# A change to a kernel

A Trainium2 kernel in raw Bass. Each change is traced through the code before it is run; then its result is given, and at the end why.

## The inputs

From the reference program:

~~~python
D_MODEL = 1024
BATCH = 1
SEQ = 256
DEPTH = 1
GRID_W = 64
CTX_LEN = 256
N_MIXERS = 2
A_HEADS = 4
A_DK = 128
A_DV = 256
N_DIR = 2
CHUNK = 64
D_FF = 2816
EPS = 1e-6
A_PROJ = 2 * A_HEADS * A_DK + A_HEADS * A_DV + D_MODEL + 2 * N_DIR * A_HEADS
N_A = sum(1 for i in range(DEPTH) if i % N_MIXERS == 0)
N_B = DEPTH - N_A
DEPTH_2 = 2
N_A_LAYERS = DEPTH_2 // 2
N_B_LAYERS = DEPTH_2 - N_A_LAYERS
N_SUBLAYERS = 3
GLA_HEADS = 4
GLA_DK = D_MODEL // 2 // GLA_HEADS
GLA_DV = D_MODEL // GLA_HEADS
GLA_GATE_RANK = 16
GLA_TAU = 16.0
GLA_CHUNK = 64
MLA_HEADS = 8
QK_NOPE = 128
QK_ROPE = 64
V_HEAD = 128
KV_LORA = 256
Q_LORA = 384
ROPE_THETA = 10000.0
Q_BLOCK = 128
MAX_POS_OFFSET = 1024
_drawn_inputs = setup_inputs
def setup_inputs(seed=0):
    out = dict(first_inputs(seed))
    for name, value in second_inputs(seed + 1).items():
        if name != "x":
            out[name + "_2"] = value
    return out
def setup_inputs(seed=0):
    import zlib
    import numpy as np
    out = dict(_drawn_inputs(seed))
    spreads = {}
    factors = {'g_ffn': 3.145,
     'a_head_gain': 5.197,
     'f_b_conv': 8.0,
     'kv_cond_b_2': 8.0,
     'mla_g_q_2': 3.983}
    for name, (base, spread) in spreads.items():
        noise = np.random.default_rng([zlib.crc32(name.encode()), seed]).standard_normal(out[name].shape)
        drawn = base * np.exp(spread * noise) if base else spread * noise
        out[name] = __import__('jax').numpy.asarray(drawn.astype(out[name].dtype))
    for name, factor in factors.items():
        out[name] = (out[name] * factor).astype(out[name].dtype)
    return out
~~~

## The kernel

This version passes the check below. Parts that the changes do not touch are left out, as marked.

~~~python
import concourse.bass as bass
from concourse import mybir
from contextlib import ExitStack
import numpy as np
D, SEQ, FF = 1024, 256, 2816
P = 128
DT = D // P
FT = FF // P
HEADS, DK, DV, CHUNK = 4, 128, 256, 64
MLA_HEADS, ROPE, Q_LORA = 8, 64, 384
EPS = 1e-6
TILES = 16
# ... lines 13 to 27 left out
N_MOD = 208
# ... lines 29 to 32 left out
STAGES = ["lstm", "f0", "f1", "gla", "f2", "f3", "mla", "f4"]
# ... lines 34 to 48 left out
N_COLS = _at
# ... lines 50 to 56 left out
def build(nc, w_stream, m_stream, w_gup, xT, ctxT, c_cols, c_row, c2_row, cols_d, const_d,
# ... lines 58 to 62 left out
    with ctx:
        def sb(name, shape, dt=f32):
            return ctx.enter_context(nc.sbuf_tensor(name, shape, dt))
        sems = {}
        def sem(name):
            if name not in sems:
                sems[name] = ctx.enter_context(nc.semaphore(name))
            return sems[name]
# ... lines 71 to 78 left out
        con = sb("con", [P, N_CONST])
        cb = sb("cb", [P, D])
        T = sb("T", [P, 4, SEQ])
        TX = T[:].rearrange("p a (b c) -> p (a b) c", b=2)
        SGC = sb("SGC", [P, 4, SEQ])
        SG, CG = SGC[:, 0:3], SGC[:, 3]
        TW = SGC[:].rearrange("p (a b) c -> p a (b c)", a=2)
        rd = sb("rd", [P, 2, SEQ])
        lnt = sb("lnt", [P, SEQ])
        rstd = sb("rstd", [P, 2, SEQ])
        junk = rstd[:].rearrange("p a b -> p (a b)")
        arena = sb("arena", [P, 68 * 256])
        base = nc.sbuf_base - 68 * 1024
        uc = sb("uc", [P, 6, 36])
        den = sb("den", [P, 2 * HEADS, 2])
        yr = sb("yr", [P, 2 * HEADS, 3])
        ss = sb("ss", [P, len(ROW_NORMS), 2])
        uu = sb("uu", [P, len(ROW_NORMS)])
        rl = sb("rl", [P, len(ROW_NORMS)])
        rr = sb("rr", [P, len(ROW_NORMS)])
        cols = sb("cols", [P, N_COLS])
        mod = sb("mod", [P, N_MOD])
        modc = sb("modc", [P, FIRST_MODS])
# ... lines 102 to 107 stand in the diff
        c4 = at("c4", 0, [P, DT, P], f32r)
        mrow = at("mrow", 4, [4, FIRST_MODS * P])
# ... lines 110 to 113 left out
        gfin = at("gfin", 56, [P, D])
# ... lines 115 to 120 left out
        ANG = at("ANG", 52, [P, 4, SEQ])
# ... lines 122 to 126 left out
        Q = at("Q", 24, [P, HEADS, SEQ])
        K = at("K", 28, [P, HEADS, 2 * SEQ])
        V = at("V", 36, [P, 4, HEADS, DV + 1])
        GQ = at("GQ", 0, [P, HEADS, SEQ])
# ... lines 131 to 167 left out
        banks = ctx.enter_context(nc.psum_tensor("bank", [P, 8, 512], f32))
        bank = [banks[:, b] for b in range(8)]
        block = ctx.enter_context(nc.Block())
        def col(name, j=0, n=None):
            a, w = COL[name]
            return cols[:, a + j:a + j + (n or 1)]
# ... lines 174 to 176 left out
        ident, ones = cst("ident"), cst("ones")
        cb2, crow = cst("sel"), cst("madd")
# ... lines 179 to 211 left out
        def act_first_half(act, c):
# ... lines 213 to 218 left out
            nc.scalar.activation(w_hi(c, 0, HALF), raw[:, c % RAW_SLOTS, 0:HALF], ACT.Copy).then_inc(s_hih, 1)
        def act_second_half(act, c):
            act.wait_ge(s_raw[c % RAW_SLOTS], 16 * (c // RAW_SLOTS + 1))
            nc.scalar.activation(w_hi(c, HALF, CW), raw[:, c % RAW_SLOTS, HALF:], ACT.Copy).then_inc(s_hi, 1)
# ... lines 223 to 231 left out
        def act_split(act, c):
# ... lines 233 to 237 left out
            nc.scalar.activation(w_hi(c, 0, CW), raw[:, c % RAW_SLOTS], ACT.Copy).then_inc(s_hi, 1)
# ... lines 239 to 386 left out
        def act_squares(act, n, src, wait=None, table=True):
            if table:
                act.preload_act_table_set(LN_EXP)
            for j in range(NORMS[n]):
# ... lines 391 to 394 left out
                nc.scalar.activation(sq(n)[:, j], src(j), ACT.Square).then_inc(s_sq, 1)
# ... lines 396 to 400 left out
        def dve_first_pairs(dve):
# ... lines 402 to 405 left out
            nc.vector.tensor_tensor(SQF[:, 0:2], SQF[:, 0:2], SQF[:, 4:6], ALU.add).then_inc(s_pair, 1)
# ... lines 407 to 431 left out
        def link(dve, ins):
            vsteps[0] += 1
            ins.then_inc(s_vstep, 1)
            dve.wait_ge(s_vstep, vsteps[0])
# ... lines 436 to 446 left out
        def dve_modulate(dve, n, A, sh, stage, src, hi=hhi, lo=hlo):
            u0 = U[stage]
            dve.wait_ge(s_rstd, n + 1)
            for j in range(DT + 1):
                if j < DT:
                    if u0 or j >= 3:
                        dve.wait_ge(s_h, u0 + max(j - 2, 0))
                    nc.vector.scalar_tensor_tensor(out=T[:, j % 3], in0=src[:, j], scalar=A(j), in1=rs(n),
                                                   op0=ALU.mult, op1=ALU.mult).then_inc(s_t, 1)
                if j:
                    k = j - 1
                    dve.wait_ge(s_hhi, u0 + k + 1)
                    nc.vector.scalar_tensor_tensor(out=lo[:, k], in0=T[:, k % 3], scalar=sh(k),
                                                   in1=hi[:, k].bitcast(f32), op0=ALU.add,
                                                   op1=ALU.subtract).then_inc(s_h, 1)
        def act_modulate(act, sh, stage, hi=hhi, between=lambda j: None):
# ... lines 463 to 468 left out
        for _name in ("x1", "ctx", "lstm_y", "f0", "f1", "gla", "gla_y", "f2", "f3", "kv", "mla", "mla_y", "f4"):
# ... lines 470 to 474 left out
        def second_ready(name, k):
            return U[name] + len(PIECES) + k + 1
# ... lines 477 to 485 stand in the diff
        PRE = {"f0": (24, 32, 2), "f1": (M_COND[0], M_COND[0] + 8, 3), "gla": (M_COND[0] + 24, M_COND[0] + 32, 4),
# ... lines 487 to 493 stand in the diff
            _n += 8 if _s == "f0" else 4
        OUT_LAST = {"lstm": C_LSTM + 16, "gla": C_GLA + 16, "mla": C_MLA_OUT + 3}
        for _f in range(5):
            OUT_LAST[f"f{_f}"] = C_FFN[_f] + FFN_CHUNKS - 1
        def rn(kind, stage, t):
            return ROW_NORMS.index((kind, stage, t))
        def xrow(t, h):
            return X[:, t, h * 512:(h + 1) * 512]
        KEPT = ("f3", "mla")
# ... lines 503 to 508 left out
        def turned_from(pre):
            return 16 * (PRES.index(pre) if pre else len(PRES))
        def pe_pre(pe, pre, t, halves=(0, 1)):
            for half in halves:
                pe.wait_ge(s_xn, 4 * PRES.index(pre) + 2 * t + half + 1)
                for j in range(4 * half, 4 * half + 4):
                    if t == 0 and j == (4 if pre in KEPT else 6):
                        pe.wait_ge(s_t, MODULATED[pre] + 1)
                    if t == 0 and j == 6 and pre in KEPT:
                        pe.wait_ge(s_vt, PRES.index(pre) + 1)
                    nc.tensor.transpose(turned(pre, t, j), XN[:, j * P:(j + 1) * P], ident).then_inc(s_tpn, 1)
# ... lines 520 to 522 left out
        def pe_turn_out(pe, t):
            for j in range(DT):
                if t == 0 and j % 4 == 0:
                    pe.wait_ge(s_xu, XU["f4"] + j // 4 + 1)
                if t == 0:
                    nc.tensor.transpose(turned_out(t, j), X[:, t, j * P:(j + 1) * P], ident).then_inc(s_tpn, 1)
                else:
                    mm(turned_out(t, j), X[:, t, j * P:(j + 1) * P], ident, j % 4 == 0)
        def pe_add_out(pe):
            pe.wait_ge(s_dg, 1)
            for j in range(DT):
                if j % 4 == 0:
                    pe.wait_ge(s_tw, 4 * STAGES.index("f4") + 3 + j // 4)
# ... lines 536 to 539 left out
        def dve_half(dve, n):
            dve.wait_ge(s_xsq, OTHERS.index(n) + 1)
            nc.vector.tensor_scalar(uu[:, n:n + 1], ss[:, n, 0:1], 1.0 / D, EPS, ALU.mult, ALU.add).then_inc(s_uu, 1)
# ... lines 543 to 545 left out
        def act_row_rstd(act, n, src, wait, out=False, between=None):
            for h in range(2):
# ... lines 548 to 557 left out
                else:
                    ins.then_inc(s_xsq, 1)
                    act.wait_ge(s_xsq, OTHERS.index(n) + 1)
                if h == 0 and between is not None:
                    between()
            if not out:
                act.wait_ge(s_uu, OTHERS.index(n) + 1)
            alink(act, nc.scalar.activation(rl[:, n:n + 1], ss[:, n, 1:2], ACT.Ln, bias=uu[:, n:n + 1], scale=1.0 / D))
            nc.scalar.activation(rr[:, n:n + 1], rl[:, n:n + 1], ACT.Exp, scale=-0.5).then_inc(s_rr, 1)
        def act_turned_out(act, t):
            act.wait_ge(s_tpn, turned_from(None) + 8 * t + 8)
            nc.scalar.activation(OUT[:, 4:8, t * P:(t + 1) * P], four(bank[(7, 5)[t]][:]), ACT.Copy).then_inc(s_fo, 1)
# ... lines 570 to 595 left out
        def act_boundary(act, stage):
            pre = NEXT[stage]
            for t in range(2):
# ... lines 599 to 620 left out
                elif t:
                    n = rn("post", "f4", 1)
                    act.wait_ge(s_rr, n + 1)
                    nc.scalar.activation(XN[:, 0:P], ident, ACT.Copy, scale=rr[:, n:n + 1]).then_inc(s_dg, 1)
# ... lines 625 to 648 left out
        def dve_first_piece(dve, name, i):
# ... lines 650 to 653 left out
            else:
                dve.wait_ge(s_vt, PRES.index(name) + 1)
# ... lines 656 to 658 left out
        def dve_pre(dve, pre, t):
            p = PRES.index(pre)
            n = rn("pre", pre, t)
            dve.wait_ge(s_rr, rn("fin", "f0", t) + 1 if pre == "f1" else n + 1)
            if p or t:
                dve.wait_ge(s_tpn, 16 * p + 8 * t)
            for h in range(2):
                rows = XN[:, h * 512:(h + 1) * 512]
                nc.vector.tensor_scalar(rows, rows if pre == "f1" else xrow(t, h), rr[:, n:n + 1], None,
# ... lines 668 to 685 left out
                    nc.vector.tensor_tensor(tok(hlo, k, 1), TX[:, k], tok(hhi, k, 1).bitcast(f32),
                                            ALU.subtract).then_inc(s_h, 1)
# ... lines 688 to 695 stand in the diff
                dve.wait_ge(s_ysq, 4 * POSTS.index(stage) + 2 * t + h + 1)
            if t:
                dve.wait_ge(s_xu, XU[stage] + h + 1)
            twc[0] += 1
            nc.vector.tensor_tensor(TW[:, h], out_bank(t, h), crow[:, h * 512:(h + 1) * 512],
# ... lines 701 to 707 stand in the diff
                if stage in PLAIN:
                    nc.vector.tensor_tensor(xrow(t, h), xrow(t, h), TW[:, h], ALU.add).then_inc(s_xu, 1)
                    if stage == "f0":
                        dve.wait_ge(s_xu, XU[stage] + 2 * t + h + 1)
                        nc.vector.tensor_tensor(XN[:, h * 512:(h + 1) * 512], xrow(t, h),
                                                gfin[:, h * 512:(h + 1) * 512], ALU.mult).then_inc(s_xg, 1)
                else:
                    n = rn("post", stage, t)
                    dve.wait_ge(s_rr, n + 1)
                    nc.vector.scalar_tensor_tensor(out=xrow(t, h), in0=TW[:, h], scalar=rr[:, n:n + 1],
                                                   in1=xrow(t, h), op0=ALU.mult, op1=ALU.add).then_inc(s_xu, 1)
                behind(h)
            if stage == "f0":
                nf, np_ = rn("fin", stage, t), rn("pre", "f1", t)
                dve.wait_ge(s_xsq, OTHERS.index(nf) + 1)
                link(dve, nc.vector.tensor_scalar(uu[:, nf:nf + 1], ss[:, nf, 0:1], 1.0 / D, EPS, ALU.mult, ALU.add))
                dve.wait_ge(s_xsq, OTHERS.index(np_) + 1)
                link(dve, nc.vector.tensor_scalar(uu[:, np_:np_ + 1], ss[:, np_, 0:1], 1.0 / D, None, ALU.mult))
                dve.wait_ge(s_x2, t + 1)
                nc.vector.scalar_tensor_tensor(out=uu[:, nf:nf + 1], in0=ss[:, nf, 1:2], scalar=1.0 / D,
                                               in1=uu[:, nf:nf + 1], op0=ALU.mult, op1=ALU.add).then_inc(s_uu, 1)
                dve.wait_ge(s_uu, OTHERS.index(nf) + 1)
                nc.vector.scalar_tensor_tensor(out=uu[:, np_:np_ + 1], in0=uu[:, nf:nf + 1], scalar=EPS,
                                               in1=uu[:, np_:np_ + 1], op0=ALU.mult, op1=ALU.add).then_inc(s_uu, 1)
        def dve_final_rows(dve, t):
            n = rn("fin", "f0", t)
            dve.wait_ge(s_rr, rn("pre", "f1", t) + 1)
# ... lines 735 to 738 left out
        def dve_boundary(dve, stage):
            pre = NEXT[stage]
            for t in range(2):
# ... lines 742 to 751 left out
                elif t == 0 or stage != "f4":
                    dve_update(dve, stage, t)
                if pre and stage != "f0":
# ... lines 755 to 761 left out
                    nc.vector.tensor_copy(OUT[:, 0:4, t * P:(t + 1) * P], four(bank[(6, 4)[t]][:])).then_inc(s_fo, 1)
            if pre == "mla":
# ... lines 764 to 785 stand in the diff
                dve.wait_ge(s_cb, 2 if u else 1)
            a = FIRST_MODS + u
            nc.vector.scalar_tensor_tensor(out=unit_row(u), in0=unit_row(u), scalar=1.0,
                                           in1=(cb if u < COND_UNITS else cb2)[:],
                                           op0=ALU.mult, op1=ALU.mult, accum_out=mod[:, a:a + 1]).then_inc(s_mused, 1)
# ... lines 791 to 794 left out
        def dve_mod_bias(dve, a, b):
            dve.wait_ge(s_mused, b - FIRST_MODS)
            link(dve, nc.vector.tensor_tensor(mod[:, a:b], mod[:, a:b], cols[:, a:b], ALU.add))
        def dve_coef_pre(dve, q, scale_at, g, src=None):
            src = mod if src is None else src
# ... lines 800 to 814 stand in the diff
            if pre == "f0":
                g = col("g_ffn", 0, 8)
            elif pre == "kv":
                g = col("kv_g", 0, DT)
            else:
                layer, sub = {"f1": (0, 0), "gla": (0, 1), "f2": (0, 2), "f3": (1, 0), "mla": (1, 1), "f4": (1, 2)}[pre]
                g = ng(layer, sub, 0)
            dve_coef_pre(dve, q, at_, g)
        def ng(layer, sub, post):
            return col("norm_g", ((layer * 3 + sub) * 2 + post) * DT, DT)
        def mcol(a):
            return lambda j: mod[:, a + j:a + j + 1]
        def cq(q):
            return lambda j: coef[:, q, j:j + 1]
        s_silu, s_prod = sem("hidden_silu"), sem("hidden_product")
# ... lines 830 to 850 left out
        def pe_ffn(pe, f):
# ... lines 852 to 873 left out
            for t in range(2, FT):
# ... lines 875 to 881 left out
                elif t == 5:
                    pe.wait_ge(s_prod, FT * f + 2)
# ... lines 884 to 896 left out
                pe_down_pair(pe, c0 + FT)
            for d in range(2 if f == 0 else 0, last):
# ... lines 899 to 908 stand in the diff
                pe.wait_ge(s_lo, c0 + FT + last + 2)
            pe.wait_ge(s_hid, FT * (f + 1))
# ... lines 911 to 922 left out
        def conv_columns(t):
            return [cols[:, COL[n][0] + t:COL[n][0] + t + 1] for n in ("cw0", "cw1", "cw2", "cb")]
        def act_ffn(act, f, rows=lambda t: None, after=()):
# ... lines 926 to 928 left out
            nc.scalar.activation(TW[:, 0], bank[4][:], ACT.Copy).then_inc(s_ub, 1)
# ... lines 930 to 934 left out
            nc.scalar.activation(TW[:, 1], bank[5][:], ACT.Copy).then_inc(s_ub, 1)
# ... lines 936 to 943 left out
            def part(t):
                b = up_pair(t)
                act.wait_ge(s_pe, c0 + t + 1)
                if t >= 4:
                    act.wait_ge(s_prod, FT * f + t - 1)
                nc.scalar.activation(GU[:, t % 2], banks[:, b:b + 2, SEQ:], ACT.Copy).then_inc(s_part, 1)
            for t in range(FT):
# ... lines 951 to 970 left out
                act.wait_ge(s_prod, FT * f + t + 1)
                nc.scalar.activation(hid_hi[:, t], T[:, t % 3], ACT.Copy).then_inc(s_hidhi, 1)
                if f == 0 and 0 < t < FT - 2:
                    act_split(act, c0 + t + 5)
                rows(t)
# ... lines 976 to 989 stand in the diff
        FIRST = [(2, 3, 4, 5)] + [(2, 3, 4)] * 4
        SKIPPED = (1, 2, 4)
# ... lines 992 to 994 left out
        def dve_ffn(dve, f, after_up=lambda t: None, after=()):
            c0, after = C_FFN[f], dict(after)
            def parts(t):
                b = up_pair(t)
                dve.wait_ge(s_part, ADDS * f + t - 1)
                nc.vector.tensor_tensor(GU[:, t % 2], GU[:, t % 2], banks[:, b:b + 2, 0:SEQ], ALU.add)\
# ... lines 1001 to 1005 left out
            for t in range(FT):
# ... lines 1007 to 1018 left out
                if f == 0:
# ... lines 1020 to 1023 left out
                    nc.vector.scalar_tensor_tensor(out=CG[:, 64:256], in0=gate[:, 0:192], scalar=w[0], in1=CG[:, 64:256],
                                                   op0=ALU.mult, op1=ALU.add).then_inc(s_cstep, 1)
                    dve.wait_ge(s_cstep, 2 * t + 2)
                    nc.vector.scalar_tensor_tensor(out=CG[:, 0:192], in0=gate[:, 64:256], scalar=w[2], in1=CG[:, 0:192],
                                                   op0=ALU.mult, op1=ALU.add).then_inc(s_conv, 1)
# ... lines 1029 to 1039 left out
                nc.vector.tensor_tensor(T[:, t % 3], SG[:, t % 3], value, ALU.mult).then_inc(s_prod, 1)
# ... lines 1041 to 1064 left out
        s_ga, s_gd = sem("gate_exp_ln"), sem("gate_rows")
        s_uT, s_uc = sem("u_columns"), sem("u_columns_read")
        s_os, s_sg = sem("o_bank_read"), sem("o_sigmoid")
        s_s = sem("qk_scores")
        s_arg, s_e = sem("decay_exponents"), sem("decay_weights")
# ... lines 1070 to 1072 left out
        s_y = sem("gated_tile")
# ... lines 1074 to 1079 left out
        s_zero = sem("zeros_set")
# ... lines 1081 to 1083 left out
        def pe_lstm(pe):
# ... lines 1085 to 1091 left out
            pe.wait_ge(s_zero, 1)
# ... lines 1093 to 1173 left out
            def turn_head(h):
                pe.wait_ge(s_yn, 2 * h + 2)
                if h:
                    pe.wait_ge(s_y, 2 * h)
                for v in range(2):
                    for t in range(2):
                        ins = nc.tensor.transpose(turned_bank(h)[:, v * SEQ + t * P:v * SEQ + (t + 1) * P],
                                                  YB[:, h % 2, t, v * P:(v + 1) * P], ident)
# ... lines 1182 to 1186 left out
            def out_chunk(j):
                pe.wait_ge(s_lo, c + 14 + j)
                pe.wait_ge(s_h, U["lstm_y"] + 2 * j + 2)
                if j < 2:
                    pe_out_chunk(pe, c + 13 + j, 2 * j, hhi, hlo, j == 0, None if j else (s_y, 2 * HEADS - 2))
            pe.wait_ge(s_in[5], 16)
# ... lines 1193 to 1198 stand in the diff
            for t in range(2):
                ins = nc.tensor.transpose(bank[1][:, (4 + t) * 36:(5 + t) * 36], th[:, t * P:(t + 1) * P],
                                          ident[0:36, 0:36])
# ... lines 1202 to 1207 stand in the diff
            output_gate(1)
            scores(1)
# ... lines 1210 to 1227 left out
            turn_head(2)
            out_chunk(0)
# ... lines 1230 to 1236 stand in the diff
            act.wait_ge(s_in[0], 16)
            nc.scalar.activation(scol[:], ccol[:], ACT.Silu).then_inc(s_scol, 1)
# ... lines 1239 to 1241 left out
            for n in range(2):
                nc.scalar.activation(c4[:, :, 2 * n:2 * n + 1], scol[:, :, n:n + 1], ACT.Copy).then_inc(s_c4h, 1)
# ... lines 1244 to 1246 left out
            def x_tokens(n):
                act.wait_ge(s_xt, n + 1)
                t, h = GROUPS[n]
                nc.scalar.activation(xrow(t, h), bank[X_BANKS[n]][:], ACT.Copy).then_inc(s_xc, 1)
# ... lines 1251 to 1260 left out
            for g in (2, 3):
                act.wait_ge(*((s_mg, 3) if g == 2 else (s_pe, DT)))
                nc.scalar.activation(mrow[:, g * 512:(g + 1) * 512], bank[g][0:4], ACT.Copy).then_inc(s_mrow2, 1)
# ... lines 1264 to 1294 left out
            def decay(h, d):
                e = EF[h % 2]
                act.wait_ge(s_arg, 4 * h + 4)
# ... lines 1298 to 1303 left out
            def gate_read(j):
                act.wait_ge(s_pe, c + 9 + j + 1)
                nc.scalar.activation(flat(OS[:, 2 * j:2 * j + 2]), bank[3][:], ACT.Copy).then_inc(s_os, 1)
# ... lines 1307 to 1321 left out
            def round_head(h):
                for j in (2 * h, 2 * h + 1):
                    act.wait_ge(s_y, j + 1)
                    nc.scalar.activation(hhi[:, j], T[:, j % 4], ACT.Copy).then_inc(s_hhi, 1)
# ... lines 1326 to 1364 left out
            round_head(2)
            rows_rstd(3, 0)
# ... lines 1367 to 1374 stand in the diff
            nc.vector.memset(eps[:], EPS)
# ... lines 1376 to 1381 stand in the diff
            nc.vector.tensor_tensor(c4[:, :, 1:4:2], scol[:], c4[:, :, 0:4:2].bitcast(f32), ALU.subtract)\
                .then_inc(s_c4, 1)
# ... lines 1384 to 1395 left out
            nc.vector.tensor_reduce(CG[:, 0:2 * FIRST_MODS],
                                    bank[7][:, SEQ:SEQ + 4 * FIRST_MODS].rearrange("p (m t) -> p m t", t=2), AX.X, ALU.add)\
# ... lines 1398 to 1400 left out
            link(dve, nc.vector.tensor_tensor(mod[:, 0:FIRST_MODS], pm[:, 0], cols[:, 0:FIRST_MODS], ALU.add))
            dve_coef_pre(dve, 1, 8, col("g_mix", 0, 8))
# ... lines 1403 to 1434 left out
            link(dve, nc.vector.tensor_tensor_scan(g_all[0:36], ones[0:36, 0:1].to_broadcast([36, 512]), gf[:], 0.0,
                                                   ALU.mult, ALU.add))
            link(dve, nc.vector.tensor_tensor(gi[:], gi[:], g_all[0:36], ALU.subtract))
            link(dve, nc.vector.tensor_tensor_scan(gf[:], gi[:], gi[:], 0.0, ALU.max, ALU.max))
            nc.vector.tensor_tensor(ga[:], gf[:], g_all[0:36], ALU.add).then_inc(s_gr, 1)
# ... lines 1440 to 1451 left out
            def values_read(half):
                if half == 0:
                    nc.vector.memset(V[:, :, :, DV:], 1.0)
                dve.wait_ge(s_pe, c + 7 + 2 * half)
# ... lines 1456 to 1466 stand in the diff
            madd = cst("madd").rearrange("p (d s t) -> p d s t", d=2, s=2)
            def exponents(h):
# ... lines 1469 to 1472 left out
                for d in (1, 0):
                    for st in range(2):
                        nc.vector.scalar_tensor_tensor(out=e[:, d, 2 + st], in0=bank[2][:, d * SEQ:(d + 1) * SEQ],
                                                       scalar=uc[:, 2 + st, 32 * d + h:32 * d + h + 1],
                                                       in1=madd[:, d, st], op0=ALU.add, op1=ALU.add)\
                            .then_inc(s_arg, 1)
# ... lines 1479 to 1494 left out
            def directions(h, t):
                u = 2 * h + t
                dve.wait_ge(s_y0, u + 1)
                nc.vector.scalar_tensor_tensor(out=YA[:, t], in0=row_bank(t, 1)[:, 0:DV], scalar=den[:, u, 1:2],
                                               in1=YA[:, t], op0=ALU.mult, op1=ALU.add).then_inc(s_y1, 1)
# ... lines 1500 to 1505 left out
            def gated(h):
# ... lines 1507 to 1510 left out
                for v in range(2):
                    nc.vector.scalar_tensor_tensor(out=T[:, 2 * (h % 2) + v], in0=turned_bank(h)[:, v * SEQ:(v + 1) * SEQ],
                                                   scalar=col("gain", 2 * h + v), in1=OS[:, 2 * h + v],
                                                   op0=ALU.mult, op1=ALU.mult).then_inc(s_y, 1)
# ... lines 1515 to 1518 left out
                    nc.vector.tensor_tensor(hlo[:, j], T[:, j % 4], hhi[:, j].bitcast(f32), ALU.subtract)\
                        .then_inc(s_h, 1)
# ... lines 1521 to 1527 stand in the diff
            mods(dve, 1)
# ... lines 1529 to 1583 left out
        def act_swiglu(act, f):
            stage = f"f{f}"
            def rows(t):
                if f == 1 and t == 2:
                    act_cos_sin(act)
                if f == 0 and t == 1:
                    act.dma_start(ANG[:, 3].bitcast(i32), pos_d.partition_broadcast(P)).then_inc(s_pos, 16)
# ... lines 1591 to 1626 left out
        def pe_gla(pe):
            c = C_GLA
            pe.wait_ge(s_lo, c + 2)
            for t in range(2):
                for k in range(DT):
                    pe.wait_ge(s_h, second_ready("gla", k) if t else first_ready("gla", k))
# ... lines 1633 to 1647 left out
            for h in range(HEADS):
# ... lines 1649 to 1663 left out
                pe_pair(pe, c + 9 + j, (6, 4)[j % 2])
            def scores(h):
# ... lines 1666 to 1674 stand in the diff
                ins.then_inc(s_att, 1)
            def updates(h):
                pe.wait_ge(s_kut, h + 1)
                if h:
                    pe.wait_ge(s_st, 3 * h)
                for n in range(3):
# ... lines 1681 to 1683 left out
            def output(h):
# ... lines 1685 to 1688 left out
                if h == 2:
                    pe.wait_ge(s_y, 2 * HEADS + 2)
# ... lines 1691 to 1724 left out
            output(2)
            output(3)
# ... lines 1727 to 1734 stand in the diff
        def act_gla(act):
            c = C_GLA
# ... lines 1737 to 1740 left out
            nc.scalar.activation(GV[:, 0, 0:512], bank[4][:], ACT.Copy).then_inc(s_gvb, 1)
            act_split(act, c + 3)
            act.wait_ge(s_pe, c + 2)
            nc.scalar.activation(GV[:, 1, 0:512], bank[5][:], ACT.Copy).then_inc(s_gvb, 1)
# ... lines 1745 to 1747 left out
            for h in range(HEADS):
                nc.scalar.activation(LA[:, h], bank[4 + h // 2][:, (h % 2) * SEQ:(h % 2 + 1) * SEQ], ACT.Identity,
                                     bias=col("b_gla", h)).then_inc(s_zr, 1)
# ... lines 1751 to 1763 left out
            def keys_read(h):
# ... lines 1765 to 1767 left out
                nc.scalar.activation(flat(kut[h % 2][:]), bank[1][:, 0:SEQ], ACT.Copy).then_inc(s_kut, 1)
# ... lines 1769 to 1774 left out
            def round_head(h):
                for j in (2 * h, 2 * h + 1):
                    act.wait_ge(s_y, 2 * HEADS + j + 1)
# ... lines 1778 to 1783 stand in the diff
            keys_read(1)
            act_split(act, c + 13)
# ... lines 1786 to 1788 left out
            for h in range(HEADS):
# ... lines 1790 to 1794 left out
                    act_split(act, c + 15)
                if h == 3:
# ... lines 1797 to 1803 stand in the diff
            c = C_GLA
            dve_gate_coef(dve, "gla")
# ... lines 1806 to 1821 left out
            link(dve, nc.vector.scalar_tensor_tensor(out=flat(LA[:]), in0=flat(LA[:]), scalar=0.0, in1=flat(LB[:]),
                                                     op0=ALU.min, op1=ALU.subtract))
            for h in range(HEADS):
                ins = nc.vector.tensor_tensor_scan(LB[:, h], cst("reset"), LA[:, h], 0.0, ALU.mult, ALU.add)
# ... lines 1826 to 1853 left out
            def states(h):
# ... lines 1855 to 1858 left out
                for n in range(1, 3):
                    dve.wait_ge(s_st, 3 * h + n)
                    nc.vector.scalar_tensor_tensor(out=ST[h % 2][:, n], in0=ST[h % 2][:, n - 1],
                                                   scalar=eb4[:, 4 * h + n, CHUNK - 1:CHUNK],
                                                   in1=upd(n), op0=ALU.mult, op1=ALU.add).then_inc(s_st, 1)
            def finish_head(h):
# ... lines 1865 to 1872 left out
                for v in range(2):
                    nc.vector.tensor_tensor(T[:, v], T[:, v], SR[:, 2 * h + v], ALU.mult).then_inc(s_y, 1)
# ... lines 1875 to 1910 left out
        s_scr, s_pexp, s_pn = sem("scores_masked"), sem("scores_exp"), sem("probabilities")
        s_pt, s_ptr, s_pv = sem("probabilities_transposed"), sem("transposes_read"), sem("mla_head")
        s_mxx = sem("scores_max")
        def act_latent(act, l0, n, hi=lhi):
            for j in range(n):
                act.wait_ge(s_lt, l0 + j + 1)
                nc.scalar.activation(hi[:, j], T[:, j], ACT.Copy).then_inc(s_lhi, 1)
# ... lines 1918 to 1939 left out
        def dve_angles(dve, n):
# ... lines 1941 to 1951 left out
            src = ANG[:, 2]
            for part in (C1, C2, C3):
                link(dve, nc.vector.scalar_tensor_tensor(out=ANG[:, n], in0=ANG[:, 3], scalar=-part, in1=src,
                                                         op0=ALU.mult, op1=ALU.add))
                src = ANG[:, n]
# ... lines 1957 to 1969 left out
        def pe_kv(pe):
# ... lines 1971 to 1974 left out
            pe.wait_ge(s_h, U["mla"] + 12)
# ... lines 1976 to 1997 left out
        def act_kv(act):
# ... lines 1999 to 2004 left out
            for b in (1, 3):
                nc.scalar.activation(flat(KN[:, 2 * b:2 * b + 2]), bank[KEY_BANKS[b]][:], ACT.Copy).then_inc(s_kn, 1)
# ... lines 2007 to 2011 left out
            for t, half, b in VALUE_BANKS[1::2]:
                nc.scalar.activation(VM[:, t, half * 512:(half + 1) * 512], bank[b][:], ACT.Copy).then_inc(s_vm, 1)
# ... lines 2014 to 2038 left out
        def pe_mla(pe):
# ... lines 2040 to 2053 left out
            def scores(h):
                b = bank[score_banks[h % 2]]
                pe.wait_ge(s_qn, h // 2 + 1)
                if h >= 2:
                    pe.wait_ge(s_scr, h - 1)
# ... lines 2059 to 2067 left out
            pe.wait_ge(s_qr, 1)
            def transposes(h):
# ... lines 2070 to 2075 stand in the diff
            def values(h):
                pe.wait_ge(s_ptr, h + 1)
                pe.wait_ge(s_qn, h % 4 + 1)
                if h >= 4:
                    pe.wait_ge(s_h, U["mla_y"] + h - 3)
# ... lines 2081 to 2088 left out
            for h in range(MLA_HEADS):
                if h + 2 < MLA_HEADS:
# ... lines 2091 to 2098 stand in the diff
                        out_first(0, 1, half)
                transposes(h)
                if 0 < h < MLA_HEADS - 1:
# ... lines 2102 to 2104 left out
            values(MLA_HEADS - 1)
# ... lines 2106 to 2110 left out
            pe_out_long(pe, c + 1, 2, hhi, hlo, pre=lambda half: pe_pre(pe, "f4", 0, (half,)))
        def act_mla(act):
            c = C_MLA_OUT
            act_split(act, UQ2)
            for b in range(4):
# ... lines 2116 to 2118 left out
                nc.scalar.activation(flat(QN[:, 2 * b:2 * b + 2]), bank[QUERY_BANKS[b]][:], ACT.Copy).then_inc(s_qn, 1)
            def round_head(h):
                act.wait_ge(s_pv, h + 1)
                nc.scalar.activation(hhi[:, h], mla_out(h), ACT.Copy).then_inc(s_hhi, 1)
# ... lines 2123 to 2130 left out
            for h in range(MLA_HEADS):
                if h + 2 < MLA_HEADS:
                    exponentials(h + 1)
                act.wait_ge(s_pt, h + 1)
# ... lines 2135 to 2146 stand in the diff
        def dve_mla(dve):
            c = C_MLA_OUT
# ... lines 2149 to 2153 left out
            def softmax(h):
# ... lines 2155 to 2158 left out
                nc.vector.scalar_tensor_tensor(out=s, in0=bank[(5, 4)[h % 2]][:, 0:3 * P], scalar=(P + ROPE) ** -0.5,
                                               in1=cst("amask"), op0=ALU.mult, op1=ALU.add).then_inc(s_scr, 1)
                dve.wait_ge(s_scr, h + 1)
# ... lines 2162 to 2164 left out
                link(dve, ins)
# ... lines 2166 to 2238 left out
        def _(sp):
# ... lines 2240 to 2265 left out
            sp.dma_start(cols[:], cols_d).then_inc(s_in[1], 16)
# ... lines 2267 to 2277 left out
            sp.wait_ge(s_out, 64)
        @block.gpsimd
# ... lines 2280 to 2287 stand in the diff
def _tiles(w):
    k, m = w.shape
# ... lines 2290 to 2332 left out
def kernel(**inputs):
# ... lines 2334 to 2374 left out
    cols = np.concatenate([_feature_cols(a) for a in (
# ... lines 2376 to 2390 left out
    for name, a in data.items():
        a = np.ascontiguousarray(a)
        arrays[name] = a
        args[name] = nc.dram_tensor(name, a.shape, dt.int32 if a.dtype.kind == "i" else dt.float32,
                                    kind="ExternalInput").ap()
# ... lines 2396 to 2399 left out
~~~

## The check

Each version is built for the chip and then run in the instruction-level simulator with its race detector on. The run must end, and the outputs must be finite and agree with the reference within bounds. A version can fail by a data race, a semaphore race, a deadlock, NaN or inf, wrong values, a read of memory that it has not written, or a refusal by the build. The simulator fills memory that was never written with NaN and refuses most reads of bytes that still belong to an earlier tile. The race detector takes semaphore waits and drains, with what follows from them, as order. Queue order serves between TensorE's matmuls and transposes, except in the row-tile case below; on another engine it does not order a compute instruction's write after an earlier compute instruction's read, whatever the distance. It also counts as data races, when nothing orders them, two engines on one PSUM bank and 32-partition quadrant, reads included; two matmuls from different row tiles of one tiling mode into one bank and quadrant; and two Pool instructions in which different Q7 cores both read or both write the same 16 partitions, the cores being counted from each operand's start partition. A wait on an engine's compute instruction covers its earlier compute instructions. Most reads of SBUF or PSUM bytes last written under another tensor's name are refused, padding included.

## Change 1, to the kernel above

~~~diff
--- before.py
+++ after.py
@@ -102,6 +102,9 @@
         ccol = sb("ccol", [P, DT, 2])
         scol = sb("scol", [P, DT, 2])
         coef = sb("coef", [P, 16, DT])
+        gcol = sb("gcol", [P, 16, DT])
+        grow = sb("grow", [P, P])
+        gate_d = nc.dram_tensor("gate_rows", (9, DT, P), f32, kind="Internal").ap()
         eps = sb("eps", [P, 1])
         def at(name, kb, shape, dt=f32):
             return nc.alloc_sbuf_tensor_at(name, shape, dt, offset=base + int(kb * 1024))
@@ -477,9 +480,9 @@
         s_rr, s_tw, s_xu = sem("row_rstd"), sem("row_product"), sem("x_rows_updated")
         s_ysq, s_xsq, s_uu = sem("out_rows_squared"), sem("x_half_squared"), sem("half_mean_square")
         s_xg, s_x2 = sem("x_rows_weighted"), sem("x_second_half_squared")
-        s_crow, s_cgo = sem("gate_row_copied"), sem("gate_coefs_ready")
-        s_cgt, s_gfin = sem("gate_row_turned"), sem("final_gain_row_copied")
-        s_gft = sem("final_gain_turned")
+        s_crow, s_cgo = sem("gate_row_loaded"), sem("gate_coefs_ready")
+        s_cgt, s_gfin = sem("gate_coefs_turned"), sem("final_gain_row_loaded")
+        s_grc, s_gst = sem("gate_rows_copied"), sem("gate_row_stored")
         s_xn, s_tpn = sem("x_rows_normalised"), sem("normalised_transposed")
         POSTS = [s for s in STAGES if s not in PLAIN]
         PRES = [NEXT[s] for s in STAGES if NEXT[s]]
@@ -487,7 +490,6 @@
                "f2": (M_COND[0] + 48, M_COND[0] + 56, 5), "f3": (M_COND[1], M_COND[1] + 8, 6),
                "mla": (M_COND[1] + 24, M_COND[1] + 32, 7), "f4": (M_COND[1] + 48, M_COND[1] + 56, 8),
                "kv": (M_KV, M_KV + 8, 9)}
-        POST_COEF = {"f1": 10, "gla": 11, "f2": 12, "f3": 13, "mla": 14, "f4": 15}
         XU, _n = {}, 0
         for _s in STAGES:
             XU[_s] = _n
@@ -688,8 +690,8 @@
         twc = [0]
         def dve_product(dve, stage, t, h):
             si = STAGES.index(stage)
-            if t == 0:
-                dve.wait_ge(s_crow, 2 * si + h + 1)
+            if t == 0 and h == 0:
+                dve.wait_ge(s_crow, 16 * (si + 1))
             if stage in PLAIN or (t, h) == (1, 0):
                 dve.wait_ge(*out_ready(stage, t, h))
             else:
@@ -701,7 +703,7 @@
                                     ALU.mult).then_inc(s_tw, 1)
         def dve_update(dve, stage, t, behind=lambda h: None):
             if stage == "f0":
-                dve.wait_ge(s_gfin, 2)
+                dve.wait_ge(s_gfin, 16)
                 dve.wait_ge(s_tpn, 16 * PRES.index("f1") + 8 * t)
             for h in range(2):
                 dve.wait_ge(s_tw, twc[0] - 1 + h)
@@ -764,22 +766,31 @@
                 dve_split(dve, DQ)
             if pre:
                 dve_second_tiles(dve, pre)
-        def pe_row(pe, banks, src, done):
-            for j in range(DT):
-                ins = nc.tensor.transpose(bank[banks[j // 4]][:, (j % 4) * P:(j % 4 + 1) * P],
-                                          src[:, j:j + 1].to_broadcast([P, P]), ident)
-            ins.then_inc(done, 1)
-        def pe_gate_row(pe, stage, banks):
+        def pe_gate_row(pe, stage, out):
             pe.wait_ge(s_cgo, STAGES.index(stage) + 1)
-            src = mod[:, 16:24] if stage == "lstm" else mod[:, 40:48] if stage == "f0" else coef[:, POST_COEF[stage]]
-            pe_row(pe, banks, src, s_cgt)
-        def act_gate_row(act, stage, banks):
+            nc.tensor.transpose(out, gcol[:].rearrange("p a b -> p (a b)"), ident).then_inc(s_cgt, 1)
+        def act_gate_row(act, stage, turned_rows):
             si = STAGES.index(stage)
             act.wait_ge(s_cgt, si + 1)
             if si:
-                act.wait_ge(s_tw, 4 * si)
-            for h in range(2):
-                nc.scalar.activation(crow[:, h * 512:(h + 1) * 512], bank[banks[h]][:], ACT.Copy).then_inc(s_crow, 1)
+                act.wait_ge(s_gst, 16 * (si + (si > 1)))
+            nc.scalar.activation(grow[:], turned_rows, ACT.Copy).then_inc(s_grc, 1)
+        def pool_gate_store(pool, stage):
+            si = STAGES.index(stage)
+            pool.wait_ge(s_grc, si + 1)
+            pool.dma_start(gate_d[si], grow[DT * si:DT * si + DT]).then_inc(s_gst, 16)
+            if stage == "f0":
+                pool.dma_start(gate_d[8], grow[DT * 8:DT * 9]).then_inc(s_gst, 16)
+        def pool_gate_load(pool, stage):
+            si = STAGES.index(stage)
+            pool.wait_ge(s_gst, 16 * (si + 1 + (si > 0)))
+            if si:
+                pool.wait_ge(s_tw, 4 * si)
+            else:
+                pool.wait_ge(s_arg, 4 * HEADS)
+            pool.dma_start(crow, gate_d[si].rearrange("a b -> (a b)").partition_broadcast(P)).then_inc(s_crow, 16)
+            if stage == "f0":
+                pool.dma_start(gfin[:], gate_d[8].rearrange("a b -> (a b)").partition_broadcast(P)).then_inc(s_gfin, 16)
         def dve_mod_unit(dve, u):
             dve.wait_ge(s_mod[unit_slot(u)], 16 * unit_loads(u))
             if u in (0, COND_UNITS):
@@ -800,15 +811,20 @@
             link(dve, nc.vector.scalar_tensor_tensor(out=coef[:, q], in0=src[:, scale_at:scale_at + DT], scalar=1.0,
                                                      in1=g, op0=ALU.add, op1=ALU.mult))
         def dve_gate_coef(dve, stage):
+            si = STAGES.index(stage)
+            if si:
+                dve.wait_ge(s_cgt, si)
             if stage in PLAIN:
                 a = 16 if stage == "lstm" else 40
                 dve.wait_ge(s_mused, a + 8 - FIRST_MODS)
-                nc.vector.tensor_tensor(mod[:, a:a + 8], mod[:, a:a + 8], cols[:, a:a + 8], ALU.add).then_inc(s_cgo, 1)
+                if stage == "f0":
+                    link(dve, nc.vector.tensor_copy(gcol[:, 8], col("g_final", 0, 8)))
+                nc.vector.tensor_tensor(gcol[:, si], mod[:, a:a + 8], cols[:, a:a + 8], ALU.add).then_inc(s_cgo, 1)
                 return
             layer, sub, w = {"f1": (0, 0, 0.5), "gla": (0, 1, 1.0), "f2": (0, 2, 0.5),
                              "f3": (1, 0, 0.5), "mla": (1, 1, 1.0), "f4": (1, 2, 0.5)}[stage]
             a = M_COND[layer] + (3 * sub + 2) * DT
-            nc.vector.scalar_tensor_tensor(out=coef[:, POST_COEF[stage]], in0=mod[:, a:a + DT], scalar=w,
+            nc.vector.scalar_tensor_tensor(out=gcol[:, si], in0=mod[:, a:a + DT], scalar=w,
                                            in1=ng(layer, sub, 1), op0=ALU.mult, op1=ALU.mult).then_inc(s_cgo, 1)
         def dve_pre_coef(dve, pre):
             _, at_, q = PRE[pre]
@@ -899,10 +915,7 @@
                 pe.wait_ge(s_lo, c0 + FT + d + 1)
                 if d == 2:
                     pe.wait_ge(s_prod, FT * (f + 1) - 2)
-                    pe_gate_row(pe, name, (4, 5))
-                if d == 3 and f == 0:
-                    pe.wait_ge(s_prod, FT)
-                    pe_row(pe, (6, 7), col("g_final", 0, 8), s_gft)
+                    pe_gate_row(pe, name, bank[4][:, 0:P])
                 pe.wait_ge(s_hid, FT * f + 2 * d + 2)
                 pe_out_chunk(pe, c0 + FT + d, 2 * d, hid_hi, hid_lo, d == 0)
             if f > 2:
@@ -976,14 +989,9 @@
             for d in range(FT // 2 - 1):
                 act_split(act, c0 + FT + d + 3)
                 if d == 2:
-                    act_gate_row(act, f"f{f}", (4, 5))
+                    act_gate_row(act, f"f{f}", bank[4][:, 0:P])
                 if d == PRELOAD_AT[f]:
                     act.preload_act_table_set(LN_EXP)
-                if d == 3 and f == 0:
-                    act.wait_ge(s_gft, 1)
-                    for h in range(2):
-                        nc.scalar.activation(gfin[:, h * 512:(h + 1) * 512], bank[6 + h][:], ACT.Copy)\
-                            .then_inc(s_gfin, 1)
                 if d in after:
                     after[d]()
         PRELOAD_AT = [4] * 5
@@ -1193,6 +1201,8 @@
             pe.wait_ge(s_gd, 1)
             pe.wait_ge(s_vb, 4)
             rows(0)
+            pe.wait_ge(s_zero, 2)
+            pe_gate_row(pe, "lstm", bank[1][:, 256:256 + P])
             for st in range(4):
                 ins = nc.tensor.transpose(bank[1][:, st * 36:(st + 1) * 36], ut[:, st * P:(st + 1) * P],
                                           ident[0:36, 0:36])
@@ -1202,6 +1212,7 @@
             ins.then_inc(s_uT, 1)
             values(3)
             pe.wait_ge(s_uc, 1)
+            pe.wait_ge(s_grc, 1)
             scores(0)
             output_gate(0)
             rows(1)
@@ -1230,7 +1241,6 @@
             turn_head(3)
             out_chunk(1)
             pe.wait_ge(s_y1, 2 * HEADS)
-            pe_gate_row(pe, "lstm", (5, 6))
             pe_out_last(pe, c + 15, 4, hhi, hlo, HEAD_TAIL, lambda: out_chunk(2), lambda: out_chunk(3))
         def act_lstm(act):
             c = C_LSTM
@@ -1367,8 +1377,6 @@
             rows_rstd(3, 1)
             act_split(act, c + 17)
             round_head(HEADS - 1)
-            act.wait_ge(s_arg, 4 * HEADS)
-            act_gate_row(act, "lstm", (5, 6))
             act_split(act, c + 18)
         def dve_lstm(dve):
             c = C_LSTM
@@ -1376,6 +1384,7 @@
             nc.vector.memset(c4[:].bitcast(f32), 0.0).then_inc(s_eps, 1)
             nc.vector.memset(gi[:], 0.0)
             nc.vector.memset(ut[:], 0.0).then_inc(s_zero, 1)
+            nc.vector.memset(gcol[:], 0.0).then_inc(s_zero, 1)
             nc.vector.memset(mt[:], 0.0)
             nc.vector.memset(th[:], 0.0)
             dve.wait_ge(s_c4h, 2)
@@ -1456,11 +1465,13 @@
                 for b in (0, 2):
                     nc.vector.tensor_copy(V[:, b, 2 * half:2 * half + 2, 0:DV],
                                           bank[b + 4 * half][:].rearrange("p (h v) -> p h v", h=2)).then_inc(s_vb, 1)
+            dve_gate_coef(dve, "lstm")
             values_read(0)
             mods(dve, 2)
             dve_split(dve, c + 9)
             dve.wait_ge(s_uT, 1)
             nc.vector.tensor_copy(flat(uc[:]), bank[1][:, 0:216]).then_inc(s_uc, 1)
+            nc.vector.tensor_copy(grow[:], bank[1][:, 256:256 + P]).then_inc(s_grc, 1)
             mods(dve, 2)
             dve_split(dve, c + 10)
             dve.wait_ge(s_uc, 1)
@@ -1521,7 +1532,6 @@
             dve.wait_ge(s_in[5], 16)
             exponents(0)
             mods(dve, 2)
-            dve_gate_coef(dve, "lstm")
             values_read(1)
             dve_split(dve, c + 11)
             weighted(0)
@@ -1666,9 +1676,13 @@
                 if h:
                     pe.wait_ge(s_attr, h)
                     pe.wait_ge(s_kut, h)
+                if h == 1:
+                    pe.wait_ge(s_grc, STAGES.index("gla") + 1)
                 for t in range(2):
                     tt = slice(t * P, (t + 1) * P)
                     mm(bank[0][:, tt], GK[:, h, tt], GQ[:, h, tt], t == 0)
+                if h == 0:
+                    pe_gate_row(pe, "gla", bank[1][:, 256:256 + P])
                 for t in range(2):
                     tt = slice(t * P, (t + 1) * P)
                     ins = nc.tensor.transpose(bank[1][:, tt], GKU[:, h, tt], ident)
@@ -1727,8 +1741,6 @@
             pe_stat(pe, N_GHEAD + 2)
             out_chunk(0)
             pe_stat(pe, N_GHEAD + 3)
-            pe.wait_ge(s_y, 4 * HEADS - 2)
-            pe_gate_row(pe, "gla", (6, 5))
             pe_out_long(pe, c + 14, 2, hhi, hlo, lambda n: pe.wait_ge(s_h, U["gla_y"] + 2 * n + 4),
                         lambda half: pe_pre(pe, "f2", 0, (half,)))
         flat = lambda x: x.rearrange("p a b -> p (a b)")
@@ -1778,6 +1790,7 @@
                     nc.scalar.activation(hhi[:, j], T[:, j % 2], ACT.Copy).then_inc(s_hhi, 1)
             act_split(act, c + 11)
             keys_read(0)
+            act_gate_row(act, "gla", bank[1][:, 256:256 + P])
             gate_read(0)
             act_split(act, c + 12)
             gate_read(1)
@@ -1797,7 +1810,6 @@
                     act_split(act, c + 16)
                 round_head(h)
             act_split(act, c + 17)
-            act_gate_row(act, "gla", (6, 5))
             act_split(act, c + 18)
             act_boundary(act, "gla")
         def dve_gla(dve):
@@ -2070,6 +2082,10 @@
                 pe.wait_ge(s_pn, h + 1)
                 if h:
                     pe.wait_ge(s_ptr, h)
+                if h == 0:
+                    pe_gate_row(pe, "mla", bank[6][:, 3 * P:])
+                if h == 1:
+                    pe.wait_ge(s_grc, STAGES.index("mla") + 1)
                 for n in range(3):
                     ins = nc.tensor.transpose(bank[6][:, n * P:(n + 1) * P], SC[:, h % 2, n * P:(n + 1) * P], ident)
                 ins.then_inc(s_pt, 1)
@@ -2091,8 +2107,6 @@
                     scores(h + 2)
                 if h == MLA_HEADS - 1:
                     values(h - 1)
-                    pe.wait_ge(s_scr, MLA_HEADS)
-                    pe_gate_row(pe, "mla", (5, 4))
                     pe.wait_ge(s_lo, c + 1)
                     pe.wait_ge(s_h, U["mla_y"] + 6)
                     for half in range(2):
@@ -2135,12 +2149,13 @@
                 if h >= 2:
                     act.wait_ge(s_pv, h - 1)
                 nc.scalar.activation(PT[:, h % 2], bank[6][:, 0:3 * P], ACT.Copy).then_inc(s_ptr, 1)
+                if h == 0:
+                    act_gate_row(act, "mla", bank[6][:, 3 * P:])
                 if h:
                     round_head(h - 1)
                 if h == MLA_HEADS - 2:
                     exponentials(h + 1)
             round_head(MLA_HEADS - 1)
-            act_gate_row(act, "mla", (5, 4))
             for j in range(2, 6):
                 act_split(act, c + j)
             act_boundary(act, "mla")
@@ -2280,8 +2295,13 @@
         def _(pool):
             pool.wait_ge(s_lo, C_LSTM + 1)
             pool.dma_start(cb[:], c_row.partition_broadcast(P)).then_inc(s_in[4], 16)
+            pool_gate_store(pool, "lstm")
             pool.wait_ge(s_bc, HEADS)
             pool.dma_start(cb2, c2_row.partition_broadcast(P)).then_inc(s_c2, 16)
+            pool_gate_load(pool, "lstm")
+            for stage in STAGES[1:]:
+                pool_gate_store(pool, stage)
+                pool_gate_load(pool, stage)
 def _feature_cols(a):
     import numpy as np
     return np.asarray(a).reshape(-1, P).T
~~~

### Trace

1. The diff, in order.
- Tensors: new `gcol` [P,16,8], `grow` [P,P], DRAM `gate_d` (9,8,P).
- Semaphores: `s_crow`, `s_gfin` become DMA counts; `s_gft` goes; `s_grc`, `s_gst` are new; `POST_COEF` goes.
- `dve_product`, `dve_update`: waits become `16 * (si + 1)` and 16.
- Helpers: one 128x128 transpose, one ACT copy to `grow`, Pool store and load. `dve_gate_coef` writes `gcol[:, si]`.
- FFN: gate row in bank 4 columns 0:128; `gfin` turn in banks 6,7 removed.
- LSTM: gate row in bank 1 columns 256:384, copied by DVE; coefficients moved earlier; `gcol` memset; old banks 5,6 row removed.
- GLA: row moved to bank 1 columns 256:384 in `scores(0)`; a `s_y` wait removed.
- MLA: row moved to bank 6 columns 384:512 in `transposes(0)`; a `s_scr` wait removed.
- Pool: stores and loads for eight stages.

2. Layout. The transpose gives `grow[8*a+j, p] = gcol[p, a, j]`. `grow[DT*si:DT*si+DT]` is 8 partitions by 128, matching `gate_d[si]`. Flattened, position `j*128+p` is feature `j*128+p`, the old row's order. si=0 uses rows 0:8, si=3 rows 24:32, si=7 rows 56:64. The final gain uses rows 64:72 and `gate_d[8]`. `crow` has 2*2*256 = 1024 columns, as many as the broadcast row. Weights 0.5 and 1.0 are unchanged. Unused columns are zero from the memset, so no NaN enters the matmul-style transpose. The values agree.

3. `gcol` initialisation. `memset(gcol)` and the later write of `gcol[:, 0]` are both on DVE. Does anything order them? Between them stand calls such as `link(dve, nc.vector.tensor_tensor(mod[:, 0:FIRST_MODS], ...))`, which wait for a later DVE instruction, and that covers the memset. PE waits `s_zero` 2 and then `s_cgo` 1. For later stages `dve.wait_ge(s_cgt, si)` puts the new column after the previous whole-tile PE read. For f0 the column 8 copy is linked before the `s_cgo` increment.

4. Store counts. After lstm `s_gst` is 16; f0 adds two DMAs, giving 48; f1 64; gla 80; f2 96; f3 112; mla 128; f4 144. `pool_gate_load` waits `16*(si+1+(si>0))`: 16, 48, 64, ..., 144. ACT's `16*(si+(si>1))` is 16 for f0, 48 for f1, 64 for gla, 112 for mla, each the full count of the preceding stores. The Trainium skill warns that two DMAs sharing a semaphore make partial counts meaningless. The only pair in flight together is f0's, and nobody waits for 32. The next store needs the next `s_grc`, whose ACT copy waits for the full total. No semaphore race.

5. `s_grc` has two incrementing engines. Can ACT's f0 copy satisfy the wait for 1 first? ACT waits `s_gst` 16, which comes from the Pool store after `s_grc` 1. DVE is therefore first. The same chain orders each overwrite of `grow` after the store DMA read it.

6. Loads into `crow`. The old contents are `madd`. `exponents` increments `s_arg` four times per head, and Pool waits 16, after all four heads. Later loads wait `s_tw` 4*si, all products of earlier stages. Product si waits `s_crow` 16*(si+1), and load si+1 is issued only after product si. One load is in flight at a time. DRAM is read only after its store's full count.

7. `gfin`, arena 56 to 60 KiB. The old write was at d == 3, after `s_prod` FT; PE now waits only FT-2 before the f0 row. Does the DMA start earlier than DVE's last up tiles? ACT reaches d == 2 after its loop over t, whose last trip waits `s_prod` FT*f+22. The DMA follows that ACT copy through `s_grc` and `s_gst`, so all 22 products precede it. ANG ends at 56 KiB, so it does not overlap. DVE reads `gfin` after `s_gfin` 16.

8. LSTM bank 1. PE passes `s_vb` 4, `rows(0)`, `s_zero` 2 and `s_cgo` 1, then writes columns 256:384, followed by the 36-column transposes in 0:216, disjoint. DVE waits `s_uT`, which covers the earlier transpose, then copies `uc` and `grow`. PE waits `s_uc` and `s_grc` before `scores(0)`. One DVE reader and ordered PE writes leave no bank collision from these lines.

9. Does that wait close a cycle? DVE issues `dve_gate_coef(dve, "lstm")` before `values_read(0)`, and PE needs `s_cgo` only after `s_vb` 4. The coefficient needs `s_mused` >= 24 - FIRST_MODS. `mrow` holds four groups of 512, which is 16*128, so FIRST_MODS is 16 and the need is 8 units. The units run on the same DVE queue. The move passes three printed `mods(dve, 2)`, so 8 units must lie earlier. Those earlier `mods` calls are in lines left out; a shortage would hang DVE. The printed lines show neither.

10. Pool order in LSTM. The store precedes the `cb2` load, which waits `s_bc` HEADS. The store needs `s_grc` 1, which precedes all head work in DVE order, and units 0..7 use `cb`, loaded before the store. No cycle there.

11. GLA. DVE writes `gcol[:, 3]` at the top of `dve_gla`, waiting `s_cgt` 3, reached in f1. PE writes 256:384, then GKU at 0:256. ACT runs `keys_read(0)` and the row copy, incrementing `s_grc` to 4; PE waits `s_kut` and `s_grc` 4 before `scores(1)`. The bank of `updates` is in lines left out. The removed `s_y` 14 wait guarded banks 6,5 of the old row. `pe_out_long` followed that row while it still awaited ACT, so its matmuls would not have been using those banks, and each keeps its `s_h` wait.

12. MLA. Columns 384:512 are beside the three 128-column transposes. ACT copies PT for h = 0, then the row; PE waits `s_ptr` 1 and `s_grc` 7 before `transposes(1)`. Index of mla is 6, so 7 is right. The removed `s_scr` 8 guarded banks 5,4, and `out_first` ran while the old row waited in 5,4, so it did not write them. PE now needs `s_cgo` 7 already at h = 0; the mla call of `dve_gate_coef` is in lines left out.

13. FFN. Bank 4 is still guarded by `s_prod` FT*(f+1)-2. Later reuse of bank 4 by the next stage's matmuls follows `s_xn`, hence products, hence `s_crow`, hence `s_gst` and the ACT copy of `grow`. That replaces the old direct chain.

14. Pool progress. Load si needs `s_tw` 4*si, which depends only on stages before si; store si+1 is needed only in stage si+1. The sequence store, load never inverts. The final pair is f4.

15. Legality. DMAs touch SBUF and DRAM only, in fp32; ACT and DVE read PSUM and write SBUF. Growth is 1 KiB per partition; the total cannot be formed.

16. Weighing. No printed line gives a fault. The remaining risk is a hang in the early coefficient waits of steps 9 and 12. The riskiest new access is the DMA into `crow` over `madd`, closed by `pool.wait_ge(s_arg, 4 * HEADS)` and `pool.wait_ge(s_tw, 4 * si)`. The forecast is that it passes.

Verdict before the run: it passes the check (chance of passing: 75 in 100).

### Result

The version passed the check. It also gave the right result on a Trainium2 chip.

## Why change 1 passed

A near version failed with a data race:

~~~text
PsumBankConflict: PSUM bank conflict (core 0): DVE READ(bank) and the earlier PE WRITE(bank) both use PSUM bank 1, partitions 0-31, and nothing orders them: the earlier instruction is PE instruction #604 and engine DVE is only synchronized with PE instructions through #603.
Prior Instruction I-798 :  PE Matmult wait:S[gate_coefs_ready]>=1 out=[dt.float32@bank_set+768:[[4096, 128], [1, 128]]] in=[dt.float32@con_set:[[3200, 128], [1, 128]], dt.float32@gcol_set:[[128, 128], [1, 128]]] start_tensor_calc=True stop_tensor_calc=True is_transpose=True tile_size=(128, 128) tile_position=(0, 0)  update:S[gate_coefs_turned]++1
[cut]
~~~

From that version to this one (the hunks that bear on the fault; 2 others are left out):

~~~diff
--- before.py
+++ after.py
@@ -1202,4 +1202,6 @@
             pe.wait_ge(s_vb, 4)
             rows(0)
+            pe.wait_ge(s_zero, 2)
+            pe_gate_row(pe, "lstm", bank[1][:, 256:256 + P])
             for st in range(4):
                 ins = nc.tensor.transpose(bank[1][:, st * 36:(st + 1) * 36], ut[:, st * P:(st + 1) * P],
@@ -1209,6 +1211,4 @@
                                           ident[0:36, 0:36])
             ins.then_inc(s_uT, 1)
-            pe.wait_ge(s_zero, 2)
-            pe_gate_row(pe, "lstm", bank[1][:, 256:256 + P])
             values(3)
             pe.wait_ge(s_uc, 1)
@@ -1472,5 +1472,4 @@
             dve.wait_ge(s_uT, 1)
             nc.vector.tensor_copy(flat(uc[:]), bank[1][:, 0:216]).then_inc(s_uc, 1)
-            dve.wait_ge(s_cgt, 1)
             nc.vector.tensor_copy(grow[:], bank[1][:, 256:256 + P]).then_inc(s_grc, 1)
             mods(dve, 2)
~~~

The easiest place to break is PSUM bank 1 in the LSTM. There `pe_gate_row(pe, "lstm", bank[1][:, 256:256 + P])` shares a bank with the transposes that DVE reads as `bank[1][:, 0:216]`. The columns are disjoint, but that does not help: the check counts two engines on one bank and 32-partition quadrant, and the Trainium skill's PSUM page says a different address there still collides.

In this version PE issues the row before the `ut` and `th` transposes, the last of which carries `ins.then_inc(s_uT, 1)`. A wait on an engine's compute instruction covers its earlier compute instructions, so `dve.wait_ge(s_uT, 1)` orders both DVE reads after the row.

The near version issued the row after that increment. Its message says so: the row is PE #604, waiting on `gate_coefs_ready` and writing `bank_set+768`, which is 512 + 256, so bank 1 column 256. DVE was synchronized only through #603, which is likely the `s_uT` transpose. The DVE read is not named. It is likely the `uc` copy, because the `grow` copy stood behind `dve.wait_ge(s_cgt, 1)`, which covers the row. With the row moved, that wait is no longer needed. Afterwards `pe.wait_ge(s_uc, 1)` and `pe.wait_ge(s_grc, 1)` hold PE until both DVE reads are done, before `scores(0)`.

The trace in hindsight. The forecast was right. Step 8 decided it: it puts the row ahead of the 36-column transposes and says "DVE waits `s_uT`, which covers the earlier transpose". The final step ranked the `crow` load as riskiest, whereas the near failure was in bank 1, which step 8 had already closed.

Steps 9 and 12 left coefficient timing to left-out lines; the run ended, so no hang arises there. Step 11's claim about `pe_out_long` and step 12's about `out_first` were inferred from old ordering, with their banks not printed; the pass shows no reported conflict, not that the inference is the reason. Step 13's chain also leans on left-out lines.

To carry over. When a transpose is added to a PSUM bank and 32-partition quadrant that another engine reads, check that something orders the two, for example that it is issued no later than the PE instruction whose increment that reader waits on (its own increment serves too), or that PE waits for that reader before issuing it, even if the columns are disjoint.
